# A change to a kernel

A Trainium2 kernel in Tile. Each change is traced through the code before it is run; then its result is given, and at the end why.

## The inputs

From the reference program:

~~~python
D_MODEL = 2048
BATCH = 1
SEQ = 256
DEPTH = 2
D_MIX = D_MODEL
HEAD_DIM = 128
N_HEADS_A = 8
N_HEADS_B = 8
D_A = N_HEADS_A * HEAD_DIM
D_B = N_HEADS_B * HEAD_DIM
IDX_HEADS = 16
IDX_DIM = 64
TOPK_MAX = 256
Q_BLOCK = 128
RET_CHUNK = 128
N_BUCKETS = 32
MAX_EXACT = 16
MAX_DISTANCE = 128
ROPE_BASE = 10000.0
EPS = 1e-6
IN_SIZES = (D_A, HEAD_DIM, HEAD_DIM, D_A, IDX_HEADS * IDX_DIM, IDX_DIM, IDX_HEADS, D_B, D_B, D_B, D_B)
N_IN = 2 * D_A + 2 * HEAD_DIM + IDX_HEADS * IDX_DIM + IDX_DIM + IDX_HEADS + 4 * D_B
DEPTH_2 = 1
PLE_DIM = 256
D_CONV = D_MODEL // 2
CONV_K = 3
D_REC = D_MODEL // 2
HG_HEAD_DIM = 128
HG_HEADS = D_REC // HG_HEAD_DIM
HG_VDIM = D_REC // HG_HEADS
CHUNK = 64
LB_FLOOR = 1e-30
IN_SPLITS = [D_CONV, D_CONV, D_CONV, D_CONV,
             D_REC, D_REC, D_REC, D_REC,
             D_MODEL, D_MODEL]
IN_COLS = sum(IN_SPLITS)
_drawn_inputs = setup_inputs
def setup_inputs(seed=0):
    out = dict(first_inputs(seed))
    for name, value in second_inputs(seed + 1).items():
        if name != "x":
            out[name + "_2"] = value
    return out
def setup_inputs(seed=0):
    import zlib
    import numpy as np
    out = dict(_drawn_inputs(seed))
    spreads = {}
    factors = {'q_norm_gain': 8.0,
     'k_norm_gain': 8.0,
     'ret_norm_gain': 4.968,
     'norm_mix_g_2': 4.236,
     'hg_norm_g_2': 64.0,
     'ple_norm_g_2': 64.0,
     'final_norm_g_2': 7.743,
     'p_2': 8.0,
     'w_ple_gate_2': 8.0,
     'w_ple_proj_2': 8.0}
    for name, (base, spread) in spreads.items():
        noise = np.random.default_rng([zlib.crc32(name.encode()), seed]).standard_normal(out[name].shape)
        drawn = base * np.exp(spread * noise) if base else spread * noise
        out[name] = __import__('jax').numpy.asarray(drawn.astype(out[name].dtype))
    for name, factor in factors.items():
        out[name] = (out[name] * factor).astype(out[name].dtype)
    return out
~~~

## The kernel

This version passes the check below. Parts that the changes do not touch are left out, as marked.

~~~python
import math
from collections import deque
import numpy as np
import concourse.bass as bass
import concourse.tile as tile
from concourse import mybir
F32 = mybir.dt.float32
F32R = mybir.dt.float32r
BF = mybir.dt.bfloat16
I32 = mybir.dt.int32
U8 = mybir.dt.uint8
AF = mybir.ActivationFunctionType
OP = mybir.AluOpType
AX = mybir.AxisListType
PSUM = bass.MemoryType.PSUM
DRAM = bass.MemoryType.DRAM
P = 128
S = 256
# ... lines 19 to 24 left out
LN2 = math.log(2.0)
def shape_constants():
    f = np.float32
    i = np.arange(P)
# ... lines 29 to 37 stand in the diff
    diff = np.arange(S)[None, :] - i[:, None]
    dec = np.where(diff >= 0, np.exp(lg[:, None, None] * np.maximum(diff, 0)), 0.0) * SCALE
    dec = np.concatenate([dec, dec[:, :, :P]], 2)
    lev = np.zeros((P, 7, P), np.int32)
    for n in range(7):
        L = 1 << n
        lev[:, n, :] = ((i[:, None] // (2 * L) == i[None, :] // (2 * L))
                        & ((i[:, None] // L) % 2 == 0) & ((i[None, :] // L) % 2 == 1))
    return {
        "k_blob": np.ascontiguousarray(blob, dtype=f),
        "k_dec": np.ascontiguousarray(dec.transpose(1, 0, 2), dtype=f),
        "k_lev": np.ascontiguousarray(lev.reshape(P, 7 * P)),
    }
def build(tc, a, out):
    nc = tc.nc
    V, A, T, G, Y = nc.vector, nc.scalar, nc.tensor, nc.gpsimd, nc.sync
    from contextlib import ExitStack
    es = ExitStack()
    with es:
        con = es.enter_context(tc.tile_pool(name="con", bufs=1))
        wp = es.enter_context(tc.tile_pool(name="wp", bufs=1))
        pp = es.enter_context(tc.tile_pool(name="pp", bufs=1, space=PSUM))
        dr = es.enter_context(tc.tile_pool(name="dr", bufs=1, space=DRAM))
        def mmt():
            return pp.tile([P, 512], F32, name="mm", tag="mm", bufs=4)
        def trt():
            return pp.tile([P, 512], F32, name="tr", tag="tr", bufs=2)
        def mst():
            return pp.tile([P, 512], F32, name="ms", tag="ms", bufs=2)
        def ev():
# ... lines 68 to 74 stand in the diff
            for _ in range(n):
                while bg:
                    try:
                        next(bg[0])
                        bg.rotate(-1)
# ... lines 80 to 94 stand in the diff
            y = sm(n, "ry")
            A.activation(y, v, AF.Ln)
            A.activation(y, y, AF.Exp, scale=-0.5)
            q = sm(n, "rq")
            V.scalar_tensor_tensor(q, y, -0.5, y, op0=OP.mult, op1=OP.mult)
            V.tensor_mul(q, q, v)
            V.scalar_tensor_tensor(y, q, 1.5, y, op0=OP.add, op1=OP.mult)
            return y
        def at_tiles():
            h = wp.tile([P, 4, P], F32R, name="ah", tag="ah", bufs=16)
            l = wp.tile([P, 4, P], F32R, name="al", tag="al", bufs=16)
            return h, l
        def split_ps(ps, gain=None):
            h, l = at_tiles()
            hf, lf = h.rearrange("p a b -> p (a b)"), l.rearrange("p a b -> p (a b)")
            if gain is None:
                A.copy(hf, ps)
                V.tensor_sub(lf, ps, hf.bitcast(F32))
            else:
                for i in range(4):
                    s = slice(i * P, (i + 1) * P)
                    A.activation(hf[:, s], ps[:, s], AF.Copy, scale=gain[:, i:i + 1])
                for i in range(4):
                    s = slice(i * P, (i + 1) * P)
                    V.scalar_tensor_tensor(lf[:, s], ps[:, s], gain[:, i:i + 1], hf[:, s].bitcast(F32),
                                           op0=OP.mult, op1=OP.subtract)
            return h, l
        def split_sb(src):
            h, l = at_tiles()
            hf, lf = h.rearrange("p a b -> p (a b)"), l.rearrange("p a b -> p (a b)")
            A.copy(hf, src)
            V.tensor_sub(lf, src, hf.bitcast(F32))
            return h, l
        def transpose4(src, rhs=None):
            ps = trt()
            for i in range(4):
                s = slice(i * P, (i + 1) * P)
                if rhs is None:
                    T.transpose(ps[:, s], src[:, s], ident)
# ... lines 134 to 160 stand in the diff
                Y.dma_start(raw[:, :, at:at + width],
# ... lines 162 to 173 stand in the diff
            def mms(ci, t, hi, lo):
                for j, kt in enumerate(chunks[ci]):
                    ah, al = aT[t][kt // 4]
                    ah, al = ah[:, kt % 4, :], al[:, kt % 4, :]
                    first = ci == 0 and j == 0
                    end = ci == last and j == 1
                    o = pts[t][:, :n]
                    T.matmul(o, ah, hi[:, j, :], start=first, stop=False)
                    T.matmul(o, ah, lo[:, j, :], start=False, stop=False)
                    T.matmul(o, al, hi[:, j, :], start=False, stop=end)
            held = range(0)
            if mode == "first":
                held = range(0, min(tw, last + 1))
            elif mode == "last":
                held = range(max(0, last + 1 - tw), last + 1)
            w = {}
            for ci, c in enumerate(chunks):
                w[ci] = wchunk(srcs, n, c[0])
                if ci not in held:
                    for t in (0, 1):
                        mms(ci, t, *w[ci])
                elif ci == held[-1]:
                    for t in (0, 1):
                        for cj in held:
# ... lines 198 to 211 stand in the diff
        lev = con.tile([P, 7, P], U8, name="lev")
        vT = con.tile([P, 128], F32, name="vT")
        vT2 = con.tile([P, 64], F32, name="vT2")
        def vecs():
            v1, v2 = ev(), ev()
            rows = [(a["norm_gain"][0], 0, 2048), (a["norm_gain"][1], 0, 2048), (a["b_mod"][0], 0, 4096),
                    (a["b_mod"][1], 0, 4096), (a["norm_mix_g_2"][0], 0, 2048), (a["ple_norm_g_2"][0], 0, 2048)]
            r = 0
            for v, c0, n in rows:
                G.dma_start(v1[r:r + n // P, 0:P], v[c0:c0 + n].rearrange("(r c) -> r c", c=P))
                r += n // P
            r = 0
            V.memset(v2[:, 0:P], 0.0)
# ... lines 225 to 245 left out
        Gm = [con.tile([P, 16], F32, name=f"Gm{l}") for l in range(2)]
        Sh = [con.tile([P, 16], F32, name=f"Sh{l}") for l in range(2)]
        def gemv(l, ranges):
            acc = b1.tile([P, 1024], F32, name="acc", tag="acc", bufs=1)
            for j in range(16):
                raw = wp.tile([P, 2, 512], F32, name="raw", tag="raw", bufs=4)
                for i, c0 in enumerate(ranges):
                    Y.dma_start(raw[:, i, :], wm[l][:, j, c0:c0 + 512])
                rf = raw.rearrange("p a b -> p (a b)")
                if j == 0:
                    V.tensor_scalar(acc, rf, ct[:, 0:1], None, op0=OP.mult)
                else:
                    V.scalar_tensor_tensor(acc, rf, ct[:, j:j + 1], acc, op0=OP.mult, op1=OP.add)
                yield acc
        def mod_quarter(l, q):
            for acc in gemv(l, [512 * q, 2048 + 512 * q]):
                yield
            pm = mst()
            for i in range(8):
                T.matmul(pm[:, i:i + 1], acc[:, i * P:(i + 1) * P], ones[:, 0:1], start=True, stop=True)
            s = slice(4 * q, 4 * q + 4)
            V.tensor_add(Sh[l][:, s], pm[:, 0:4], bshift[l][:, s])
            t = sm(4, "mq")
            V.tensor_add(t, pm[:, 4:8], bscale[l][:, s])
            V.scalar_tensor_tensor(Gm[l][:, s], t, 1.0, norm_g[l][:, s], op0=OP.add, op1=OP.mult)
# ... lines 271 to 277 stand in the diff
            for i in range(2):
                c0 = 1024 * q + 512 * i
                gb = ev()
# ... lines 281 to 287 stand in the diff
                yield from mod_quarter(l, q)
        def gates(l):
# ... lines 290 to 315 stand in the diff
                for sh in (7, 17, 27):
                    part = math.floor(rest * 2 ** sh) / 2 ** sh
                    rest -= part
                    V.scalar_tensor_tensor(ang, k, -part, ang, op0=OP.mult, op1=OP.add)
                V.scalar_tensor_tensor(ang, k, -rest, ang, op0=OP.mult, op1=OP.add)
# ... lines 321 to 369 stand in the diff
            sqs[t] = sm(4, "ssx", 4)
            for kg in range(4):
                xc[t][kg] = xs()
                Y.dma_start(xc[t][kg], a["x"][0, t * P:(t + 1) * P, kg * 512:(kg + 1) * 512])
        def square_sum(acc, src):
            junk = wp.tile([P, 512], BF, name="junk", tag="junk", bufs=1)
            n = src.shape[-1]
            A.activation(junk[:, :n], src, AF.Square, accum_out=acc)
# ... lines 378 to 390 stand in the diff
            kiT = ap.tile([P, S], F32, name="kiT")
            kaT = ap.tile([P, S], F32, name="kaT")
            va = [ap.tile([P, P], F32, name=f"va{t}") for t in range(2)]
            wi = [ap.tile([P, 16], F32, name=f"wi{t}") for t in range(2)]
            rq = [ap.tile([P, NH], F32, name=f"rq{t}") for t in range(2)]
            qiT = [[None] * 2 for _ in range(2)]
            qaT = [[None] * 2 for _ in range(2)]
            def qT():
                return ap.tile([P, 4, P], F32, name="qT", tag="qT", bufs=8)
            def sc():
                return ap.tile([P, 512], F32, name="sc", tag="sc", bufs=2)
# ... lines 402 to 415 stand in the diff
                V.tensor_copy(wi[t], pt[:, 64:80])
                A.copy(va[t], pt[:, 208:336])
                ss = sm(1, "ssk")
                square_sum(ss, e[:, 144:272])
                r = rstd(ss, 1, 1.0 / P)
                V.tensor_scalar(e[:, 144:272], e[:, 144:272], r, None, op0=OP.mult)
                ps = trt()
                T.transpose(ps[:, 0:P], e[:, 0:P], ident)
                T.transpose(ps[:, P:2 * P], e[:, 144:272], ident)
                s = slice(t * P, (t + 1) * P)
# ... lines 426 to 434 stand in the diff
                    r = rstd(ss, 4, 1.0 / P)
                    V.tensor_copy(rq[t][:, 4 * g:4 * g + 4], r)
                    ps = transpose4(e)
                    qaT[g][t] = qT()
                    A.activation(flat(qaT[g][t]), ps, AF.Copy, scale=gqk[:, l:l + 1])
                return f
            sn = [None, None]
            def select(t):
                ns = (t + 1) * P
                hb = 512 // ns
                I = ap.tile([P, S], F32, name="I", tag="I", bufs=2)
                I = I[:, 0:ns]
                for b in range(8 // hb):
# ... lines 448 to 454 left out
                    for o in range(2):
                        rl = sc()
                        A.activation(rl, pss[o], AF.Relu)
                        for i in range(hb):
                            h = 2 * (b * hb + i) + o
                            src = rl[:, i * ns:(i + 1) * ns]
# ... lines 461 to 473 left out
                V.tensor_scalar(I, I, -2e38, NEG, op0=OP.is_gt, op1=OP.mult)
                V.tensor_add(I[:, d], I[:, d], tri)
                sn[t] = I
                yield
            att = [[None] * 2 for _ in range(2)]
            def attend(t):
                ns = (t + 1) * P
                hb = 512 // ns
                nb = t + 1
                mx = ap.tile([P, NH], F32, name="mx", tag="mx", bufs=2)
                su = ap.tile([P, NH], F32, name="su", tag="su", bufs=2)
                po = None
                for b in range(NH // hb):
# ... lines 487 to 493 stand in the diff
                        T.matmul(ps[:, i * ns:(i + 1) * ns], qaT[h // 4][t][:, h % 4, :], kaT[:, 0:ns],
                                 start=True, stop=True)
                    for i in range(hb):
                        h = b * hb + i
                        V.scalar_tensor_tensor(L[:, i, :], ps[:, i * ns:(i + 1) * ns], rq[t][:, h:h + 1],
                                               L[:, i, :], op0=OP.mult, op1=OP.add)
                    V.tensor_reduce(mx[:, hs], L, axis=AX.X, op=OP.max, negate=True)
                    yield
                    for i in range(hb):
                        h = b * hb + i
                        A.activation(L[:, i, :], L[:, i, :], AF.Exp, bias=mx[:, h:h + 1],
# ... lines 505 to 514 left out
                    po = mst()
                    for i in range(hb):
                        for j in range(nb):
                            T.matmul(po[:, i * P:(i + 1) * P], PT[:, (i * nb + j) * P:(i * nb + j + 1) * P],
                                     va[j], start=j == 0, stop=j == nb - 1)
                    for i in range(hb):
                        h = b * hb + i
                        if h % 4 == 0:
                            att[t][h // 4] = xs()
                        A.activation(att[t][h // 4][:, (h % 4) * P:(h % 4 + 1) * P], po[:, i * P:(i + 1) * P],
                                     AF.Copy, scale=rs[:, i:i + 1])
                    yield
            def c_ga(g):
# ... lines 528 to 533 stand in the diff
            rT = {}
            def c_rot(n):
                def f(t, pt):
                    p4 = pt.rearrange("p (h two d) -> p h two d", two=2, d=64)
                    e, e2 = ev(), ev()
                    e4 = e.rearrange("p (h two d) -> p h two d", two=2, d=64)
                    f4 = e2.rearrange("p (h two d) -> p h two d", two=2, d=64)
                    def tab(i):
                        return cs[:, t, i, :][:, None, :].to_broadcast([P, 4, 64])
# ... lines 543 to 549 stand in the diff
                return f
            vb = [None, None]
            def c_vb(t, pt):
                vb[t] = xs()
                A.copy(vb[t], pt)
            gn = [None, None]
            def retain(g, q, k, v):
                po = [mst(), mst()]
                for h in range(4):
                    dec = ap.tile([P, 384], F32, name="dec", tag="dec", bufs=2)
                    Y.dma_start(dec, a["k_dec"][:, 4 * g + h, :])
                    ps = trt()
                    T.matmul(ps[:, 0:P], k[0][:, h, :], q[0][:, h, :], start=True, stop=True)
# ... lines 563 to 571 left out
                for t in range(2):
# ... lines 573 to 577 left out
                    var = sm(4, "var", 2)
# ... lines 579 to 581 left out
                    for h in range(4):
                        s = slice(h * P, (h + 1) * P)
                        V.tensor_scalar(gn[t][:, s], po[t][:, s], mv[:, 2 * h:2 * h + 1], r[:, h:h + 1],
                                        op0=OP.subtract, op1=OP.mult)
                    yield
            def c_gb(g):
# ... lines 588 to 626 stand in the diff
            ss = [sm(4, "ssx", 4) for _ in range(2)]
# ... lines 628 to 642 stand in the diff
                    xn[t][j] = n
                    if j == 3:
                        drain()
                        hT[t] = nxt(xn[t], ss[t])
# ... lines 647 to 658 stand in the diff
            else:
                hT = out_proj(1, yT, lambda x_, s_: build_hT(x_, s_, mix_g, None))
        b1s.close()
        w2 = a["w_in_2"][0]
        yT = [[None] * 4 for _ in range(2)]
        kts = list(range(16))
        with tc.tile_pool(name="b2", bufs=1, reuse_waits="tile") as b2:
            lb = b2.tile([P, 8], F32, name="lb")
            t1 = b2.tile([P, 8], F32, name="lb1")
            V.tensor_sub(t1, lbp, lbp)
            A.activation(t1, t1, AF.Exp)
            t2 = b2.tile([P, 8], F32, name="lb2")
# ... lines 671 to 684 left out
            def h4(name, bufs=1):
                return b2.tile([P, 4, S], F32, name=name, tag=name, bufs=bufs)
            def fl(x):
                return x.rearrange("p a b -> p (a b)")
            fT, qT2, v2, sog, on = {}, {}, [None, None], [None, None], [None, None]
            def c_f(g):
                def f(t, pt):
                    e = ev()
                    A.copy(e, pt)
                    if t == 0:
                        fT[g] = h4("fT")
                    A.copy(fT[g][:, :, t * P:(t + 1) * P], transpose4(e).rearrange("p (h t) -> p h t", h=4))
                return f
            def c_q(g):
                def f(t, pt):
                    e = ev()
                    A.activation(e, pt, AF.Silu)
                    if t == 0:
                        qT2[g] = h4("qT2")
                    A.copy(qT2[g][:, :, t * P:(t + 1) * P], transpose4(e).rearrange("p (h t) -> p h t", h=4))
# ... lines 705 to 712 left out
            def forget(g):
# ... lines 714 to 738 left out
            def hgrn(g, v):
# ... lines 740 to 751 left out
                for n in range(8):
                    L = 1 << n
# ... lines 754 to 781 left out
                for t in range(2):
# ... lines 783 to 790 left out
                    ss = sm(4, "ssq")
# ... lines 792 to 803 left out
            cg, gz, uT, cv = [None, None], [None, None], {}, {}
# ... lines 805 to 807 left out
            def c_xa(g):
                def f(t, pt):
                    if t == 0:
                        uT[g] = b2.tile([P, 4, S + 2], F32, name="uT", tag="uT", bufs=1)
                        V.memset(uT[g][:, :, 0:2], 0.0)
                    V.tensor_mul(cg[t], cg[t], pt)
                    A.copy(uT[g][:, :, 2 + t * P:2 + (t + 1) * P],
                           transpose4(cg[t]).rearrange("p (h t) -> p h t", h=4))
                    if t == 1:
                        cv[g] = h4("cv")
                        for i in range(4):
                            n = 4 * g + i
                            u, o = uT[g][:, i, :], cv[g][:, i, :]
                            V.tensor_scalar(o, u[:, 2:2 + S], conv_w[:, 16 + n:17 + n], None, op0=OP.mult)
                            V.scalar_tensor_tensor(o, u[:, 1:1 + S], conv_w[:, 8 + n:9 + n], o,
                                                   op0=OP.mult, op1=OP.add)
                            V.scalar_tensor_tensor(o, u[:, 0:S], conv_w[:, n:n + 1], o,
                                                   op0=OP.mult, op1=OP.add)
                return f
            def c_bg(t, pt):
                gz[t] = b2.tile([P, 512], F32, name="gz", tag="s2", bufs=4)
                A.copy(gz[t], pt)
            def c_za(g):
                def f(t, pt):
                    e = ev()
                    A.activation(e, pt, AF.Silu)
                    V.tensor_mul(e, e, gz[t])
                    ps = transpose4(e)
                    e2 = ev()
                    V.tensor_mul(e2.rearrange("p (h t) -> p h t", h=4), ps.rearrange("p (h t) -> p h t", h=4),
# ... lines 838 to 856 stand in the diff
                    proj2(1024, c_bg)
                    proj2(3072, c_za(0))
            proj2(512, c_cg)
            proj2(2560, c_xa(1))
            proj2(1536, c_bg)
            proj2(3584, c_za(1))
            drain()
            m = [[None] * 4 for _ in range(2)]
            sga, sgb = [None, None], [None, None]
            def c_sig(dst):
                def f(t, pt):
                    dst[t] = b2.tile([P, 512], F32, name="sg", tag="s2", bufs=4)
                    A.activation(dst[t], pt, AF.Sigmoid)
                return f
            def c_ma(j):
                def f(t, pt):
                    m[t][j] = xs()
                    V.tensor_mul(m[t][j], pt, sga[t])
# ... lines 875 to 877 left out
                def f(t, pt):
                    V.tensor_mul(sgb[t], sgb[t], pt)
                    V.tensor_add(m[t][j], m[t][j], sgb[t])
                    if j == 3:
                        mT[t][3] = split_ps(transpose4(m[t][3]))
# ... lines 883 to 908 left out
        with tc.tile_pool(name="b3", bufs=1, reuse_waits="tile") as b3:
# ... lines 910 to 925 left out
                def f(t, pt):
                    xo = ev()
                    Y.dma_start(xo, xd[t * P:(t + 1) * P, j * 512:(j + 1) * 512])
                    n = xs()
                    V.tensor_add(n, pt, xo)
                    square_sum(ss2[t][:, j:j + 1], n)
                    x2[t][j] = n
                    if j == 3:
                        hG[t] = build_hT(x2[t], ss2[t], ple_g, None)
# ... lines 935 to 946 left out
                def f(t, pt):
                    e = ev()
                    A.activation(e, pt, AF.Sigmoid)
                    V.tensor_mul(e, e, pr[t])
                    V.tensor_add(x2[t][j], x2[t][j], e)
                    square_sum(ss3[t][:, j:j + 1], x2[t][j])
                    if j == 3:
                        tot = sm(1, "tot")
                        V.tensor_reduce(tot, ss3[t], axis=AX.X, op=OP.add)
                        r = rstd(tot, 1, 1.0 / D)
                        for jj in range(4):
                            s = slice(jj * 512, (jj + 1) * 512)
                            V.scalar_tensor_tensor(x2[t][jj], x2[t][jj], r, fg_[:, s], op0=OP.mult, op1=OP.mult)
                            Y.dma_start(out[0, t * P:(t + 1) * P, s], x2[t][jj])
# ... lines 961 to 986 left out
~~~

## The check

Each version is built for the chip and then run in the instruction-level simulator with its race detector on. The run must end, and the outputs must be finite and agree with the reference within bounds. A version can fail by a data race, a semaphore race, a deadlock, NaN or inf, wrong values, a read of memory that it has not written, or a refusal by the build. The simulator fills memory that was never written with NaN and refuses most reads of bytes that still belong to an earlier tile. Tile gives a tile its slot at its first write; tiles of one tag take their slots in the order in which the code first writes them, while other ready work may be reordered; a deadlock over slots is found when the kernel is built.

## Change 1, to the kernel above

~~~diff
--- before.py
+++ after.py
@@ -29,9 +29,10 @@
     ident = np.eye(P, dtype=f)
     tri = np.where(i[None, :] <= i[:, None], 0.0, NEG).astype(f)
     inv = (f(10000.0) ** (-np.arange(64, dtype=f) / f(64))).astype(f)
-    edge = list(range(16)) + [math.ceil(16 * 8 ** (k / 16) - 1e-9) for k in range(16)] + [10 ** 6]
+    edge = list(range(16)) + [math.ceil(16 * 8 ** (k / 16) - 1e-9) for k in range(16)] + [200]
     lo = np.array([edge[b] for b in i % 32], f)
-    hi = np.array([edge[b + 1] for b in i % 32], f)
+    hi = np.array([edge[b + 1] - 1 for b in i % 32], f)
+    lo, hi = -(lo + hi) / 2, (lo - hi) / 2
     ones = np.ones((P, P), f)
     blob = np.concatenate([ident, tri, np.broadcast_to(inv, (P, 64)), lo[:, None], hi[:, None], ones], 1)
     lg = np.log1p(-np.exp2(-5.0 - np.arange(NH))).astype(np.float64)
@@ -68,7 +69,7 @@
             return wp.tile([P, 512], F32, name="ev", tag="ev", bufs=3)
         def xs():
             return wp.tile([P, 512], F32, name="xs", tag="xs", bufs=8)
-        def sm(n, name="sm", bufs=8):
+        def sm(n, name="sm", bufs=4):
             return wp.tile([P, n], F32, name=name, tag=f"{name}{n}", bufs=bufs)
         bg = deque()
         def step(n=1):
@@ -80,15 +81,17 @@
                         break
                     except StopIteration:
                         bg.popleft()
-        def drain(g=None):
-            if g is None:
-                while bg:
-                    step()
-            else:
-                for _ in g:
-                    pass
-                if g in bg:
-                    bg.remove(g)
+        done = set()
+        def mark(name, *gens):
+            for g in gens:
+                yield from g
+            done.add(name)
+        def until(name):
+            while name not in done:
+                step()
+        def drain():
+            while bg:
+                step()
         def rstd(ss, n, mean):
             v = sm(n, "rv")
             V.tensor_scalar(v, ss, mean, EPS, op0=OP.mult, op1=OP.add)
@@ -134,27 +137,31 @@
                 else:
                     T.matmul(ps[:, s], src[:, s], rhs, start=True, stop=True)
             return ps
-        def build_hT(xc, ss, gains, shifts):
+        def row_scale(ss):
             tot = sm(1, "tot")
             V.tensor_reduce(tot, ss, axis=AX.X, op=OP.add)
             r = rstd(tot, 1, 1.0 / D)
             dg = wp.tile([P, P], F32, name="dg", tag="dg", bufs=2)
             V.tensor_scalar(dg, ident, r, None, op0=OP.mult)
-            res = []
-            for kg in range(4):
-                ps = transpose4(xc[kg], dg)
-                if shifts is None:
-                    res.append(split_ps(ps, gains[:, kg * 4:kg * 4 + 4]))
+            return dg
+        def build_kg(src, dg, kg, gains, shifts):
+            ps = transpose4(src, dg)
+            if shifts is None:
+                return split_ps(ps, gains[:, kg * 4:kg * 4 + 4])
+            h32 = ev()
+            for i in range(4):
+                s = slice(i * P, (i + 1) * P)
+                k = kg * 4 + i
+                if i % 2:
+                    V.tensor_scalar(h32[:, s], ps[:, s], gains[:, k:k + 1], shifts[:, k:k + 1],
+                                    op0=OP.mult, op1=OP.add)
                 else:
-                    h32 = ev()
-                    for i in range(4):
-                        s = slice(i * P, (i + 1) * P)
-                        k = kg * 4 + i
-                        V.tensor_scalar(h32[:, s], ps[:, s], gains[:, k:k + 1], shifts[:, k:k + 1],
-                                        op0=OP.mult, op1=OP.add)
-                    res.append(split_sb(h32))
-            return res
-        nload = [0]
+                    A.activation(h32[:, s], ps[:, s], AF.Identity, scale=gains[:, k:k + 1],
+                                 bias=shifts[:, k:k + 1])
+            return split_sb(h32)
+        def build_hT(xc, ss, gains, shifts):
+            dg = row_scale(ss)
+            return [build_kg(xc[kg], dg, kg, gains, shifts) for kg in range(4)]
         def wchunk(srcs, n, kt):
             raw = wp.tile([P, 2, n], F32, name="raw", tag="raw", bufs=4)
             for w, c0, width, at in srcs:
@@ -162,12 +169,10 @@
                             w[kt * P:(kt + 2) * P, c0:c0 + width].rearrange("(k p) n -> p k n", p=P))
             hi = wp.tile([P, 2, n], F32R, name="whi", tag="whi", bufs=5)
             lo = wp.tile([P, 2, n], F32R, name="wlo", tag="wlo", bufs=5)
-            nload[0] += 1
             A.copy(hi, raw)
-            e = G if nload[0] % 4 == 0 else V
-            e.tensor_sub(lo, raw, hi.bitcast(F32))
+            V.tensor_sub(lo, raw, hi.bitcast(F32))
             return hi, lo
-        def wgroup(srcs, n, aT, kts, consumer, mode="k", tw=4):
+        def wgroup(srcs, n, aT, kts, consumer, mode="k", tw=4, pace=1):
             pts = [mmt(), mmt()]
             chunks = [kts[i:i + 2] for i in range(0, len(kts), 2)]
             last = len(chunks) - 1
@@ -198,14 +203,14 @@
                             mms(cj, t, *w[cj])
                         if mode == "last":
                             consumer(t, pts[t])
-                step()
+                step(pace)
             if mode != "last":
                 for t in (0, 1):
                     consumer(t, pts[t])
         blob = con.tile([P, 450], F32, name="blob")
         Y.dma_start(blob, a["k_blob"])
         ident, tri, inv = blob[:, 0:128], blob[:, 128:256], blob[:, 256:320]
-        blo, bhi, ones = blob[:, 320:321], blob[:, 321:322], blob[:, 322:450]
+        bmid, bhw, ones = blob[:, 320:321], blob[:, 321:322], blob[:, 322:450]
         ct = con.tile([P, 16], F32, name="ct")
         Y.dma_start(ct, a["c"].rearrange("b (p j) -> p (b j)", p=P))
         A.activation(ct, ct, AF.Silu)
@@ -271,7 +276,9 @@
             yield
         b1s = ExitStack()
         b1 = b1s.enter_context(tc.tile_pool(name="b1", bufs=1, reuse_waits="tile"))
-        gate = b1.tile([P, 2048], F32, name="gate", tag="gate", bufs=1)
+        gate = [None] * 4
+        def gt():
+            return b1.tile([P, 512], F32, name="gate", tag="gate", bufs=4)
         def mod_gate(l, q):
             for acc in gemv(l, [4096 + 1024 * q, 4096 + 1024 * q + 512]):
                 yield
@@ -281,7 +288,8 @@
                 Y.dma_start(gb, a["b_mod"][l, 4096 + c0:4096 + c0 + 512][None, :].to_broadcast([P, 512]))
                 pm = mst()
                 T.matmul(pm, ones, acc[:, i * 512:(i + 1) * 512], start=True, stop=True)
-                V.tensor_add(gate[:, c0:c0 + 512], pm, gb)
+                gate[2 * q + i] = gt()
+                V.tensor_add(gate[2 * q + i], pm, gb)
                 yield
         def mods(l, last_gate=False):
             for q in range(4):
@@ -290,26 +298,32 @@
             for q in range(2):
                 yield from mod_gate(l, q)
         biasd = dr.tile([S, NH, S], F32, name="biasd")
-        reld = dr.tile([S, S], BF, name="reld")
+        reld = dr.tile([S, S], U8, name="reld")
         xd = dr.tile([S, D], F32, name="xd")
         cs = con.tile([P, 2, 3, 64], F32, name="cs")
-        def rel_rotary(pool):
-            pt_i = pool.tile([P, 2], I32, name="pti", tag="pti", bufs=1)
+        def tmp(ap, n, dt, tag="sc"):
+            return ap.tile([P, n], dt, name="tmp", tag=tag, bufs=2)
+        def rel_rotary(ap):
+            pt_i = ap.tile([P, 2], I32, name="pti")
             Y.dma_start(pt_i, a["positions"].rearrange("b (t p) -> p (b t)", p=P),
                         allow_slow_non_contiguous=True)
-            ps_i = pool.tile([P, S], I32, name="psi", tag="psi", bufs=1)
+            ps_i = tmp(ap, S, I32)
             Y.dma_start(ps_i, a["positions"].to_broadcast([P, S]))
-            posf = sm(2, "posf", 1)
+            posf = ap.tile([P, 2], F32, name="posf")
             V.tensor_copy(posf, pt_i)
+            hp = ap.tile([P, 1], F32, name="hp")
+            V.memset(hp, math.pi / 2)
             for t in range(2):
-                rel = pool.tile([P, S], I32, name="rel", tag="rel", bufs=1)
+                rel = tmp(ap, S, I32)
                 G.tensor_tensor(rel, pt_i[:, t:t + 1].to_broadcast([P, S]), ps_i, op=OP.subtract)
-                rb = pool.tile([P, S], BF, name="relb", tag="relb", bufs=1)
+                rb = tmp(ap, S, U8, "I")
                 V.tensor_scalar(rb, rel, 0.0, 128.0, op0=OP.max, op1=OP.min)
                 Y.dma_start(reld[t * P:(t + 1) * P, :], rb)
-                ang = pool.tile([P, 64], F32, name="ang", tag="ang", bufs=1)
+            yield
+            for t in range(2):
+                ang = tmp(ap, 64, F32, "I")
                 V.tensor_scalar(ang, inv, posf[:, t:t + 1], None, op0=OP.mult)
-                k = pool.tile([P, 64], F32, name="kr", tag="kr", bufs=1)
+                k = tmp(ap, 64, F32, "I")
                 V.tensor_scalar(k, ang, 1.0 / (2 * math.pi), 12582912.0, op0=OP.mult, op1=OP.add)
                 V.tensor_scalar(k, k, 12582912.0, None, op0=OP.subtract)
                 rest = 2 * math.pi
@@ -321,49 +335,49 @@
                 V.tensor_scalar(ang, ang, 3.1415925, -3.1415925, op0=OP.min, op1=OP.max)
                 A.activation(cs[:, t, 1, :], ang, AF.Sin)
                 A.activation(k, ang, AF.Abs)
-                hp = sm(1, "hp", 1)
-                V.memset(hp, math.pi / 2)
                 A.activation(cs[:, t, 0, :], k, AF.Sin, bias=hp, scale=-1.0)
                 V.tensor_scalar(cs[:, t, 2, :], cs[:, t, 1, :], -1.0, None, op0=OP.mult)
-        def bias_table(pool):
-            rbd = pool.tile([P, 32], F32, name="rbd")
+            yield
+        def bias_table(ap):
+            rbd = ap.tile([P, 32], F32, name="rbd")
             V.memset(rbd, 0.0)
             for g in range(4):
                 G.dma_start(rbd[32 * g:32 * g + 32, 8 * g:8 * g + 8], a["rel_bias"])
             parts = []
             for i in range(3):
-                pb = pool.tile([P, 32], BF, name=f"rb{i}")
+                pb = ap.tile([P, 32], BF, name=f"rb{i}")
                 V.tensor_copy(pb, rbd)
                 if i < 2:
                     V.tensor_sub(rbd, rbd, pb)
                 parts.append(pb)
-            jobs = [(1, 0), (1, 16), (0, 0)]
+            yield
+            jobs = [(0, r) for r in range(0, 32, 8)] + [(1, r) for r in range(0, 32, 4)]
             for t, r0 in jobs:
-                ns = S if t else P
-                nr = 16 if t else 32
-                rb = pool.tile([P, nr, ns], BF, name="rb", tag="rb", bufs=1)
+                ns = (t + 1) * P
+                nr = 1024 // ns
+                rb = ap.tile([P, nr, ns], U8, name="rb", tag="rb", bufs=2)
                 for g in range(4):
                     row = t * P + 32 * g + r0
                     Y.dma_start(rb[32 * g:32 * g + 32],
                                 reld[row:row + nr, 0:ns][None].to_broadcast([32, nr, ns]))
-                rf = rb.rearrange("p a b -> p (a b)")
-                oh = pool.tile([P, 4096], BF, name="oh", tag="oh", bufs=1)
-                V.tensor_scalar(oh, rf, blo, None, op0=OP.is_ge)
-                V.scalar_tensor_tensor(oh, rf, bhi, oh, op0=OP.is_lt, op1=OP.mult)
+                oh = tmp(ap, 1024, BF)
+                A.activation(oh, rb.rearrange("p a b -> p (a b)"), AF.Abs, bias=bmid)
+                A.activation(oh, oh, AF.Relu, bias=bhw)
+                A.activation(oh, oh, AF.Relu, bias=ones[:, 0:1], scale=-1.0)
+                yield
                 for hf in range(2):
-                    bt = pool.tile([32, 2048], F32, name="bt", tag="bt", bufs=1)
-                    for i in range(4):
-                        pm = mst()
-                        c0 = hf * 2048 + i * 512
-                        for n, pb in enumerate(parts):
-                            T.matmul(pm[0:32, :], pb, oh[:, c0:c0 + 512], start=n == 0, stop=n == 2)
-                        A.copy(bt[:, i * 512:(i + 1) * 512], pm[0:32, :])
+                    pm = mst()
+                    for n, pb in enumerate(parts):
+                        T.matmul(pm[0:32, :], pb, oh[:, hf * 512:(hf + 1) * 512], start=n == 0, stop=n == 2)
+                    bt = ap.tile([P, 512], F32, name="bt", tag="L", bufs=3)
+                    A.copy(bt[0:32], pm[0:32, :])
                     h2 = nr // 2
                     b3 = bt.rearrange("p (r s) -> p r s", s=ns)
                     for g in range(4):
                         row = t * P + 32 * g + r0 + hf * h2
                         G.dma_start(biasd[row:row + h2, :, 0:ns].rearrange("r h s -> h r s"),
                                     b3[8 * g:8 * g + 8])
+                yield
         xc = [[None] * 4 for _ in range(2)]
         sqs = [None, None]
         for t in range(2):
@@ -378,13 +392,21 @@
         for t in range(2):
             for kg in range(4):
                 square_sum(sqs[t][:, kg:kg + 1], xc[t][kg])
-        with tc.tile_pool(name="t5", bufs=1, reuse_waits="tile") as t5:
-            lev_i = t5.tile([P, 7 * P], I32, name="lev_i")
-            G.dma_start(lev_i, a["k_lev"])
-            V.tensor_copy(lev.rearrange("p a b -> p (a b)"), lev_i)
-            rel_rotary(t5)
-            bias_table(t5)
-        drain(mods(0))
+        dgs = [row_scale(sqs[t]) for t in range(2)]
+        hT0 = [[None] * 4 for _ in range(2)]
+        def first_rows():
+            for q in range(4):
+                yield from mod_quarter(0, q)
+                for t in range(2):
+                    hT0[t][q] = build_kg(xc[t][q], dgs[t], q, Gm[0], Sh[0])
+                    yield
+                done.add(f"rows{q}")
+        def from_ps(pt, sb):
+            if sb:
+                return pt
+            e = ev()
+            A.copy(e, pt)
+            return e
         def layer(l, hT, ap):
             w = a["w_in"][l]
             yT = [[None] * 4 for _ in range(2)]
@@ -402,14 +424,12 @@
             def flat(x):
                 return x.rearrange("p a b -> p (a b)")
             def c_qi(g):
-                def f(t, pt):
-                    e = ev()
-                    A.copy(e, pt)
-                    ps = transpose4(e)
+                def f(t, pt, sb=False):
+                    ps = transpose4(from_ps(pt, sb))
                     qiT[g][t] = qT()
-                    V.tensor_copy(flat(qiT[g][t]), ps)
-                return f
-            def c_k(t, pt):
+                    A.copy(flat(qiT[g][t]), ps)
+                return f
+            def c_k(t, pt, sb=False):
                 e = ev()
                 A.copy(e[:, 64:400], pt[:, 0:336])
                 V.tensor_copy(e[:, 0:64], pt[:, 0:64])
@@ -426,9 +446,8 @@
                 A.copy(kiT[:, s], ps[:, 0:P])
                 A.copy(kaT[:, s], ps[:, P:2 * P])
             def c_qa(g):
-                def f(t, pt):
-                    e = ev()
-                    A.copy(e, pt)
+                def f(t, pt, sb=False):
+                    e = from_ps(pt, sb)
                     ss = sm(4, "ssq")
                     for i in range(4):
                         square_sum(ss[:, i:i + 1], e[:, i * P:(i + 1) * P])
@@ -487,7 +506,7 @@
                     hs = slice(b * hb, (b + 1) * hb)
                     L = ap.tile([P, hb, ns], F32, name="L", tag="L", bufs=3)
                     Y.dma_start(L, biasd[t * P:(t + 1) * P, hs, 0:ns])
-                    G.tensor_add(L, L, sn[t][:, None, :].to_broadcast([P, hb, ns]))
+                    V.tensor_add(L, L, sn[t][:, None, :].to_broadcast([P, hb, ns]))
                     ps = mst()
                     for i in range(hb):
                         h = b * hb + i
@@ -528,6 +547,7 @@
                 def f(t, pt):
                     e = ev()
                     A.activation(e, pt, AF.Silu)
+                    until(f"att{l}")
                     V.tensor_mul(e, e, att[t][g])
                     yT[t][g] = split_ps(transpose4(e))
                 return f
@@ -543,7 +563,7 @@
                     V.tensor_mul(e4, p4, cs[:, t, 0, :][:, None, None, :].to_broadcast([P, 4, 2, 64]))
                     V.tensor_mul(f4[:, :, 0, :], p4[:, :, 1, :], tab(2))
                     V.tensor_mul(f4[:, :, 1, :], p4[:, :, 0, :], tab(1))
-                    G.tensor_add(e, e, e2)
+                    V.tensor_add(e, e, e2)
                     ps = transpose4(e)
                     rT[n, t] = qT()
                     A.copy(flat(rT[n, t]), ps)
@@ -588,39 +608,94 @@
                 def f(t, pt):
                     e = ev()
                     A.activation(e, pt, AF.Silu)
+                    until(f"ret{l}{g}")
                     V.tensor_mul(e, e, gn[t])
                     yT[t][2 + g] = split_ps(transpose4(e), ret_g[l][:, 4 * g:4 * g + 4])
                 return f
             kts = list(range(16))
             def proj(c0, consumer, mode="k"):
-                wgroup([(w, c0, 512, 0)], 512, hT, kts, consumer, mode)
-            proj(2304, c_qi(0), "first")
-            proj(2816, c_qi(1))
-            wgroup([(w, 3328, 80, 0), (w, 1024, 256, 80)], 336, hT, kts, c_k)
-            s0 = [select(0), select(1)]
-            bg.extend(s0)
-            proj(0, c_qa(0))
-            proj(512, c_qa(1))
-            for s in s0:
-                drain(s)
-            at = [attend(0), attend(1)]
-            bg.extend(at)
-            for g in range(2):
-                proj(3408 + 512 * g, c_rot("q"))
-                proj(4432 + 512 * g, c_rot("k"))
-                proj(5456 + 512 * g, c_vb)
-                rt = retain(g, [rT["q", 0], rT["q", 1]], [rT["k", 0], rT["k", 1]], list(vb))
-                bg.append(rt)
-                if g == 0:
-                    for s in at:
-                        drain(s)
-                    proj(1280, c_ga(0))
-                    drain(rt)
-                    proj(6480, c_gb(0))
-                else:
-                    proj(1792, c_ga(1))
-                    drain(rt)
-                    proj(6992, c_gb(1), "last")
+                wgroup([(w, c0, 512, 0)], 512, hT, kts, consumer, mode, pace=pace[0])
+            ksrc = [(w, 3328, 80, 0), (w, 1024, 256, 80)]
+            pace = [2]
+            def rot_ret(g, raw):
+                for n in "qk":
+                    for t in range(2):
+                        c_rot(n)(t, raw[n, g][t])
+                        yield
+                yield from retain(g, [rT["q", 0], rT["q", 1]], [rT["k", 0], rT["k", 1]], raw["v", g])
+            if l == 0:
+                raw = {(n, g): [None, None] for n in "qkv" for g in range(2)}
+                def keep(n, g):
+                    def f(t, pt, sb=False):
+                        if not sb:
+                            e = xs()
+                            A.copy(e, pt)
+                            pt = e
+                        raw[n, g][t] = pt
+                    return f
+                def col(c0):
+                    return [(w, c0, 512, 0)]
+                groups = [(col(2304), 512, c_qi(0)), (col(2816), 512, c_qi(1)), (ksrc, 336, c_k),
+                          (col(0), 512, c_qa(0)), (col(512), 512, c_qa(1)),
+                          (col(3408), 512, keep("q", 0)), (col(4432), 512, keep("k", 0)),
+                          (col(5456), 512, keep("v", 0)),
+                          (col(3920), 512, keep("q", 1)), (col(4944), 512, keep("k", 1))]
+                held = {}
+                until("rows0")
+                for q in range(4):
+                    if q == 3:
+                        pace[0] = 2
+                        bg.append(mark("select", rel_rotary(ap), bias_table(ap)))
+                    for gi, (srcs, n, cons) in enumerate(groups):
+                        def spill(t, pt, gi=gi, n=n, cons=cons):
+                            if q == 0:
+                                if gi < 8:
+                                    held[gi, t] = wp.tile([P, 512], F32, name="sp", tag="al" if t else "ah", bufs=16)
+                                else:
+                                    held[gi, t] = gt()
+                                A.copy(held[gi, t][:, :n], pt[:, :n])
+                            else:
+                                h = held[gi, t][:, :n]
+                                V.tensor_add(h, h, pt[:, :n])
+                                if q == 3:
+                                    cons(t, held[gi, t], True)
+                        wgroup(srcs, n, hT, list(range(4 * q, 4 * q + 4)), spill, pace=1 if q < 3 else 2)
+                        if q == 3 and gi == 2:
+                            until("select")
+                            bg.append(mark("sel", select(0), select(1)))
+                    if q < 3:
+                        until(f"rows{q + 1}")
+                bg.append(mark("gemv", mark("gates0", gates(0)), mods(1)))
+                proj(5968, keep("v", 1))
+                until("sel")
+                bg.append(mark("chain", mark("att0", attend(0), attend(1)), mark("ret00", rot_ret(0, raw))))
+                proj(1280, c_ga(0))
+                proj(1792, c_ga(1))
+                proj(6480, c_gb(0))
+                bg.append(mark("ret01", rot_ret(1, raw)))
+                proj(6992, c_gb(1), "last")
+            else:
+                proj(2304, c_qi(0), "first")
+                proj(2816, c_qi(1))
+                wgroup(ksrc, 336, hT, kts, c_k)
+                bg.append(gates(1))
+                bg.append(mark("sel1", select(0), select(1)))
+                proj(0, c_qa(0))
+                proj(512, c_qa(1))
+                until("sel1")
+                bg.append(mark("att1", attend(0), attend(1)))
+                for g in range(2):
+                    proj(3408 + 512 * g, c_rot("q"))
+                    proj(4432 + 512 * g, c_rot("k"))
+                    proj(5456 + 512 * g, c_vb)
+                    bg.append(mark(f"ret1{g}", retain(g, [rT["q", 0], rT["q", 1]], [rT["k", 0], rT["k", 1]],
+                                                      list(vb))))
+                    if g == 0:
+                        proj(1280, c_ga(0))
+                        proj(6480, c_gb(0))
+                    else:
+                        proj(1792, c_ga(1))
+                        proj(6992, c_gb(1), "last")
             return yT
         def out_proj(l, yT, nxt):
             xn = [[None] * 4 for _ in range(2)]
@@ -628,15 +703,16 @@
             hT = [None, None]
             src = a["x"][0] if l == 0 else xd
             kts = [8, 9, 10, 11, 0, 1, 2, 3, 4, 5, 6, 7, 12, 13, 14, 15]
-            drain()
             if l == 0:
-                bg.append(mods(1))
+                until("gates0")
+            else:
+                drain()
             def c_out(j):
                 def f(t, pt):
                     xo = ev()
                     Y.dma_start(xo, src[t * P:(t + 1) * P, j * 512:(j + 1) * 512])
                     n = xs()
-                    V.tensor_mul(n, pt, gate[:, j * 512:(j + 1) * 512])
+                    V.tensor_mul(n, pt, gate[j])
                     V.tensor_add(n, n, xo)
                     square_sum(ss[t][:, j:j + 1], n)
                     Y.dma_start(xd[t * P:(t + 1) * P, j * 512:(j + 1) * 512], n)
@@ -647,12 +723,12 @@
                 return f
             for j in range(4):
                 wgroup([(a["w_out"][l], j * 512, 512, 0)], 512, yT, kts, c_out(j),
-                       "first" if j == 0 else "last" if j == 3 else "k")
+                       "first" if j == 0 else "last" if j == 3 else "k", pace=2)
             return hT
-        hT = [build_hT(xc[t], sqs[t], Gm[0], Sh[0]) for t in range(2)]
+        bg.append(first_rows())
+        hT = hT0
         for l in range(2):
             with tc.tile_pool(name=f"ap{l}", bufs=1, reuse_waits="tile") as ap:
-                bg.append(gates(l))
                 yT = layer(l, hT, ap)
             if l == 0:
                 hT = out_proj(0, yT, lambda x_, s_: build_hT(x_, s_, Gm[1], Sh[1]))
@@ -838,19 +914,19 @@
                                  cv[g][:, :, t * P:(t + 1) * P])
                     yT[t][g] = split_sb(e2)
                 return f
-            hg = []
+            lev_i = b2.tile([P, 7 * P], I32, name="lev_i", tag="cv")
+            Y.dma_start(lev_i, a["k_lev"])
+            V.tensor_copy(lev.rearrange("p a b -> p (a b)"), lev_i)
             for g in range(2):
-                for h in hg:
-                    drain(h)
+                if g:
+                    until("hgrn0")
                 proj2(5120 + 512 * g, c_f(g), "first" if g == 0 else "k")
-                fg = forget(g)
-                bg.append(fg)
+                bg.append(mark(f"forget{g}", forget(g)))
                 proj2(4096 + 512 * g, c_q(g))
                 proj2(6144 + 512 * g, c_v)
                 proj2(7168 + 512 * g, c_og)
-                drain(fg)
-                hg = [hgrn(g, list(v2))]
-                bg.extend(hg)
+                until(f"forget{g}")
+                bg.append(mark(f"hgrn{g}", hgrn(g, list(v2))))
                 if g == 0:
                     proj2(0, c_cg)
                     proj2(2048, c_xa(0))
~~~

### Trace

1. The diff, hunk by hunk.
- Constants: `lo`, `hi` become a negative midpoint and a negative half width; the last edge is 200.
- `sm` default bufs go from 8 to 4; `drain(g)` becomes `mark`, `until`, `drain`.
- `build_hT` splits into `row_scale` (tag `dg`, 2 slots) and `build_kg` (tags `ev`, `tr`, `ah`, `al`).
- `wchunk`: GpSimd subtraction goes to VectorE. `wgroup` gets `pace`.
- `gate`: one [P, 2048] tile becomes [P, 512] tiles of tag `gate`, 4 slots, written in `mod_gate`.
- `reld` is U8; `rel_rotary` and `bias_table` become generators on tags `sc`, `I`, `rb`, `L`.
- Setup: `first_rows`, `from_ps`; consumers take `sb`.
- Layer 0: four K quarters, sums spilled to tags `ah`, `al`, `gate`; then bg jobs `gemv`, `chain`, `ret01`.
- `out_proj`: `until("gates0")`, `gate[j]`. `lev_i` moves to tag `cv`.

2. One-hot values. The tuple assignment uses the old values, so `lo` = -mid and `hi` = -halfwidth. Bucket 31 covers 113 to 199: mid 156, half width 43. At rel 113, |113-156| - 43 = 0, and `1 - 0` gives 1. At rel 112 it is 1, giving 0. Does BF16 round? Integers up to 256 are exact in 8 significant bits, and half-integer distances stay below 128. The clamp at 128 fits U8. Values are right.

3. Job shapes. (0, r): ns 128, nr 8, r = 0, 8, 16, 24. (1, r): ns 256, nr 4, r = 0 to 28. `row + nr` covers 32 rows per g. Each half is 512 columns = h2*ns. `bt` is 2 KiB, as is `L`; `oh` of 1024 BF16 is 2 KiB, as is `sc`. Only `bt[0:32]` is written and `b3[8 * g:8 * g + 8]` reads at most partition 31. This closes.

4. Spill slots in `ah` and `al`. Can the tags overflow? For gi 0 to 7, t = 0 takes 8 slots of `ah` and t = 1 takes 8 of `al`. The row tiles `hT0` take 2 x 4 = 8 of each. That is 16 of 16. The first `yT` allocation comes in `c_ga`, after groups 0 to 4 have been consumed. The count just fits.

5. Spill slots in `gate`. `held[gi, t] = gt()` runs for gi 8 and 9 at q = 0: four tiles, so all four `gate` slots are taken. At q = 3, `cons(t, held[gi, t], True)` calls `keep`, which with `sb` true only stores `raw[n, g][t] = pt`. No copy is made. Group 8 is `keep("q", 1)`, group 9 `keep("k", 1)`. The only readers after that are `c_rot` inside `rot_ret(1, raw)`, so the four slots are held until then.

6. When are the real gate tiles first written, relative to that? `bg.append(mark("gemv", mark("gates0", gates(0)), mods(1)))` precedes `proj(5968, ...)`. `mod_gate` yields 16 times in `gemv`; its 17th resumption emits `gb = ev()`, the DMA, `pm = mst()`, the matmul and `V.tensor_add(gate[2 * q + i], pm, gb)`; the 18th emits the second set.
`bg.append(mark("ret01", rot_ret(1, raw)))` comes after proj 5968, 1280, 1792 and 6480. Each has 8 chunks at pace 2, so 16 steps; 64 in total, plus the `until` loops. `step` resumes `bg[0]` and rotates, and at most two lasting jobs share bg (`sel` or `chain`, beside `gemv`), so `gemv` gets about 32 resumptions or more. Both gate sets of q = 0 are therefore emitted before any `c_rot` of group 1. The yields left out in `select` can only add `until` steps, and these alternate too.

7. Can the scheduler still get past this by reordering? The first `tensor_add` into `gate[0]` needs a `gate` slot, so it waits for the release of `held[8, 0]` or another of the four. Until it runs, gb0 holds an `ev` slot and pm0 an `ms` slot. The same holds for gb1 and pm1 of `gate[1]`. Within a tag the first writes keep code order, so these come before the tiles of later code.
`ev` has 3 slots: gb0 and gb1 occupy two. `c_rot` does `e, e2 = ev(), ev()`; it needs both, because `held[8, 0]` is read by `e4` from p4 and by both `f4` writes, and `e` stays live until `V.tensor_add(e, e, e2)`. One slot remains for two tiles.
So `c_rot` waits for gb0 or gb1, they wait for the gate adds, and the adds wait for `c_rot`. The cycle is closed.

8. Is there a second route to the same cycle? `ms` has 2 slots, held by pm0 and pm1. `retain(0)` opens with `po = [mst(), mst()]`. `c_gb(0)` runs `until("ret00")` and multiplies its `ev` tile by `gn[t]`, which depends on those banks. Those `ev` tiles come before the ones of `c_rot` for group 1. If the gate sets precede `ret00`'s first bank write, which the counts in step 6 make very likely, this route is blocked as well.

9. Could another release free a `gate` slot? The tag has only `gt()` users: the four spills and the gate tiles. The q = 1, 2, 3 adds `V.tensor_add(h, h, pt[:, :n])` reuse the same tiles, which stay live through `raw`. Nothing else frees them.

10. Remaining places. `dgs` holds both `dg` slots until rows3, and the next `row_scale` is in `out_proj`, later. `lev_i` in tag `cv` is copied out before `c_xa` allocates `cv`. `bhw` and `bmid` slice the blob at the same columns as before. `hp` and `posf` are written before use. GpSimd keeps no PSUM operand. None of these fails earlier.

11. Weighing. Numbers, shapes and new operands close. The gate-slot cycle is independent of timing, since code order fixes the order of first writes in `ev` and `gate`. Forecast: a deadlock over tile slots, found when the kernel is built, between the layer 0 gate adds and the rotary reads of the spilled group 1 q and k tiles.

Verdict before the run: it deadlocks (chance of passing: 6 in 100).

### Result

The version deadlocked.

~~~text
DeadlockException: Deadlock detected!
Tile dec_3812 (needed by I-3813, InstDMACopy from kernel.py::580) is waiting for a slot of tag 'dec' (without tag= or offset=, a tile's tag is its name) of pool 'ap0' (bufs=2); all of that tag's slots are held by dec_3744, dec_3777.
Tile gate_3211 (needed by I-3212, InstTensorTensor from kernel.py::292) is waiting for a slot of tag 'gate' (without tag= or offset=, a tile's tag is its name) of pool 'b1' (bufs=4); all of that tag's slots are held by gate_766, gate_768, gate_817, gate_819.
Tile ms_3265 (needed by I-3266, InstMatmult from kernel.py::537) is waiting for a slot of tag 'ms' (without tag= or offset=, a tile's tag is its name) of pool 'pp' (bufs=2); all of that tag's slots are held by ms_3209, ms_3248.
Tile L_3507 (needed by I-3508, InstDMACopy from kernel.py::508) is waiting for a slot of tag 'L' (without tag= or offset=, a tile's tag is its name) of pool 'ap0' (bufs=3); all of that tag's slots are held by L_3298, L_3380, L_3452.
Tile ev_3578 (needed by I-3580, InstTensorTensor from kernel.py::563) is waiting for a slot of tag 'ev' (without tag= or offset=, a tile's tag is its name) of pool 'wp' (bufs=3); all of that tag's slots are held by ev_3207, ev_3246, ev_3501.
Tile acc_3876 (needed by I-3880, InstTensorScalarPtr from kernel.py::261) is waiting for a slot of tag 'acc' (without tag= or offset=, a tile's tag is its name) of pool 'b1' (bufs=1); all of that tag's slots are held by acc_3293.
Tile mm_3932 (needed by I-3945, InstMatmult from kernel.py::186) is waiting for a slot of tag 'mm' (without tag= or offset=, a tile's tag is its name) of pool 'pp' (bufs=4); all of that tag's slots are held by mm_3188, mm_3613, mm_3614, mm_3931.
Tile raw_4007 (needed by I-4008, InstDMACopy from kernel.py::168) is waiting for a slot of tag 'raw' (without tag= or offset=, a tile's tag is its name) of pool 'wp' (bufs=4); all of that tag's slots are held by raw_3877, raw_3951, raw_3999, raw_4003.
[cut]
~~~

## Trying a fix

Steps 5 to 7 already hold the fault: gate_3211 at line 292 waits on spills gate_766, gate_768, gate_817 and gate_819; ev_3207 and ev_3246 are the gb tiles starving ev_3578. The early "gemv" append must follow the group 1 rotary reads. The message is cut.

~~~diff
--- before.py
+++ after.py
@@ -666,5 +666,4 @@
                     if q < 3:
                         until(f"rows{q + 1}")
-                bg.append(mark("gemv", mark("gates0", gates(0)), mods(1)))
                 proj(5968, keep("v", 1))
                 until("sel")
@@ -675,4 +674,5 @@
                 bg.append(mark("ret01", rot_ret(1, raw)))
                 proj(6992, c_gb(1), "last")
+                bg.append(mark("gemv", mark("gates0", gates(0)), mods(1)))
             else:
                 proj(2304, c_qi(0), "first")
~~~

`c_gb(1)` runs `until("ret01")`, so all four spills have their last readers in the code before any gate tile, and no gb or pm of `mod_gate` precedes those readers. `until("gates0")` still emits the gates before `c_out`. At most six `xs` slots and sixteen `ah` and `al` slots are needed. `c_gb(0)` plus one `c_rot` fills `ev` exactly. The risk left is a hidden fault in lines left out or in the values, likely smaller than the chance of passing. Chance of passing: 77 in 100.

The patched version passed the check.

The run confirms that emitting the gates after group 1's rotary reads removes the deadlock; the patched version was not run on a chip. The patch cures the fault. In the code's order `gates(0)` and `mods(1)` are no longer interleaved with layer 0's last projections; moving `mods(1)` too was not tested alone. "At most six `xs` slots" is false for the layer as a whole: the `xc` tiles fill all eight until `first_rows` has read the first two of them, before the first quarter.

## Why change 1 failed

The rule, from the message and the check's text: a tag has a fixed slot count, and its tiles are first written in code order. A writer that finds no free slot waits for a holder's last use, here a last reader. If that reader is coded later, it must not itself wait, through data or another tag's slot, on that writer or on tiles held until it runs. Here it does: while the gate adds wait, `pm` tiles hold both `ms` slots, so the `po` matmul of `attend` waits, and `gb` tiles hold two `ev` slots, so the `c_rot` tiles wait. The rotary reads of group 1 come behind these. Before the change, `gate` was one [P, 2048] tile with its tag to itself, and no spill stood between the gate adds and their slot.

On a chip. The build stops while the instructions are being ordered, so no program exists and nothing reaches a chip.

The trace in hindsight. Steps 5 to 7 decided it. Step 7 is false in "One slot remains for two tiles": the message lists three holders, `ev_3207`, `ev_3246` and `ev_3501`, so none remains, and the waiting tile, `ev_3578`, is likely of group 0, not group 1. Its remark that `e` stays live until `V.tensor_add(e, e, e2)` is also short by one reader, since `transpose4(e)` reads `e` after that add; this does not change the forecast. Step 8's route through `ms` is real, but it is met earlier than `retain(0)`: at the `po` matmul of `attend`, `ms_3265`. Step 6's estimate rested partly on left-out yields; `gate_3211` being coded before the blocked `ev_3578` fits the order it claimed. Step 4's 16 of 16 holds in the patched version too. No second fault was forecast, and none showed.

To carry over. When a buffer tag is borrowed for other data, find the borrowed tiles' last reader, following references that are only kept for later. If it is coded after a writer that needs the slot, list which other slots that writer's neighbours hold while it waits, and check that the reader needs none of them, directly or through other work. Coding the last reader before that writer is the simple way to be safe.
